# A change to a kernel

A Trainium2 kernel in raw Bass. Each change is traced through the code before it is run; then its result is given, and at the end why.

## The inputs

From the reference program:

~~~python
D_MODEL = 1024
BATCH = 1
SEQ = 256
DEPTH = 2
HEAD_DIM = 64
HEADS_PER_MIXER = 4
N_MIXERS = 4
N_HEADS = N_MIXERS * HEADS_PER_MIXER
MIX_WIDTH = N_HEADS * HEAD_DIM
QKV_WIDTH = 3 * HEADS_PER_MIXER * HEAD_DIM
Q_BLOCK = 128
IDX_HEADS = 8
IDX_DIM = 64
DSA_TOPK = 256
DILATED_PAIRS = ((128, 1), (512, 4), (2048, 16))
MOBA_BLOCK = 256
MOBA_TOPK = 3
N_ALIBI_MIXERS = 3
N_ALIBI_HEADS = N_ALIBI_MIXERS * HEADS_PER_MIXER
ALIBI_MAX_EXP = 8.0
N_IN = N_MIXERS * QKV_WIDTH + IDX_HEADS * IDX_DIM + IDX_DIM + IDX_HEADS
D_FF = 2816
N_EXPERTS = 8
TOP_K_EXPERTS = 2
D_FF_EXPERT = 3584
EXPERT_BLOCK = 128
NORM_EPS = 1e-6
ADA_INIT_SCALE = 0.5
kernel_name = "hybrid_sb_dsa_dilated_moba_moe_block"
_drawn_inputs = setup_inputs
def setup_inputs(seed: int = 0) -> dict:
    key = jax.random.key(seed)
    ks = jax.random.split(key, 17)
    n_dense = (DEPTH + 1) // 2
    n_moe = DEPTH // 2
    f32 = jnp.float32
    def nrm(k, shape, fan_in):
        return jax.random.normal(k, shape, f32) * fan_in ** -0.5
    def gain(k, shape):
        return 1.0 + 0.02 * jax.random.normal(k, shape, f32)
    return {
        'x': jax.random.normal(ks[0], (BATCH, SEQ, D_MODEL), f32),
        'c': jax.random.normal(ks[1], (BATCH, D_MODEL), f32),
        'w_ada': nrm(ks[2], (DEPTH, D_MODEL, 6 * D_MODEL), D_MODEL) * ADA_INIT_SCALE,
        'b_ada': 0.02 * jax.random.normal(ks[3], (DEPTH, 6 * D_MODEL), f32),
        'g_mix': gain(ks[4], (DEPTH, D_MODEL)),
        'w_in': nrm(ks[5], (DEPTH, D_MODEL, N_IN), D_MODEL),
        'g_heads': gain(ks[6], (DEPTH, N_HEADS, HEAD_DIM)),
        'w_out': nrm(ks[7], (DEPTH, MIX_WIDTH, D_MODEL), MIX_WIDTH),
        'g_ffn': gain(ks[8], (DEPTH, D_MODEL)),
        'w_ff_gate': nrm(ks[9], (n_dense, D_MODEL, D_FF), D_MODEL),
        'w_ff_up': nrm(ks[10], (n_dense, D_MODEL, D_FF), D_MODEL),
        'w_ff_down': nrm(ks[11], (n_dense, D_FF, D_MODEL), D_FF),
        'w_router': nrm(ks[12], (n_moe, D_MODEL, N_EXPERTS), D_MODEL),
        'w_exp_gate': nrm(ks[13], (n_moe, N_EXPERTS, D_MODEL, D_FF_EXPERT), D_MODEL),
        'w_exp_up': nrm(ks[14], (n_moe, N_EXPERTS, D_MODEL, D_FF_EXPERT), D_MODEL),
        'w_exp_down': nrm(ks[15], (n_moe, N_EXPERTS, D_FF_EXPERT, D_MODEL), D_FF_EXPERT),
        'g_final': gain(ks[16], (D_MODEL,)),
    }
def setup_inputs(seed=0):
    import zlib
    import numpy as np
    out = dict(_drawn_inputs(seed))
    spreads = {}
    factors = {'g_heads': 3.708, 'g_ffn': 3.318, 'g_final': 2.875}
    for name, (base, spread) in spreads.items():
        noise = np.random.default_rng([zlib.crc32(name.encode()), seed]).standard_normal(out[name].shape)
        drawn = base * np.exp(spread * noise) if base else spread * noise
        out[name] = jnp.asarray(drawn.astype(out[name].dtype))
    for name, factor in factors.items():
        out[name] = (out[name] * factor).astype(out[name].dtype)
    return out
~~~

## The kernel

This version passes the check below. Parts that the changes do not touch are left out, as marked.

~~~python
from contextlib import ExitStack
import numpy as np
import concourse.bass as bass
from concourse import mybir
F32 = mybir.dt.float32
I32 = mybir.dt.int32
U32 = mybir.dt.uint32
ALU = mybir.AluOpType
ACT = mybir.ActivationFunctionType
AX_X = mybir.AxisListType.X
P = 128
T = 256
D = 1024
KC = D // P
DEPTH = 2
HD = 64
NH = 4
MIX = 4
QKV = 3 * NH * HD
IH = 8
# ... lines 21 to 25 left out
CW = 512
# ... lines 27 to 37 left out
SQ = P + T
ALIBI = 12
C_IDENT, C_ONES = 0, P
C_FOLD = 2 * P
# ... lines 42 to 49 left out
STICK, SPARSE, DILATED, LOCAL = range(MIX)
SEQ = (STICK, DILATED, LOCAL, SPARSE)
SLOPE_NO = {SPARSE: 0, DILATED: 1, LOCAL: 2}
TOPK_STEPS = DSA_K // 8
def plan(l):
    late = iter(range(4, 10) if l == 0 else range(9, ADA))
    out = []
    def add(*steps):
        out.extend(steps)
# ... lines 59 to 68 left out
    def ada():
        add(*[("ada", i) for what, i in out if what == "sum" and ("ada", i) not in out])
    def head(n, lo, hi):
        if lo <= n < hi:
            add(("score", n))
        if lo <= n - 2 < hi:
            add(("turn", n - 2))
        if lo <= n - 3 < hi:
            add(("pv", n - 3))
            if (n - 3) % NH == NH - 1:
                add(("out", 1 + (n - 3) // NH))
    if l == 0:
        proj(0)
        ada_sum()
        proj(1, 2, 3)
    else:
        ada_sum()
# ... lines 86 to 91 stand in the diff
            proj(6 + t)
    ada_sum()
    proj(9, 10)
    ada()
# ... lines 96 to 129 left out
    ada()
    head(8, 0, B1)
    proj(22)
    head(9, 0, B1)
    ada_sum()
# ... lines 135 to 142 stand in the diff
    if g < 5:
        return ("idxq" if g < 4 else "idxkw", l, 0)
    s, t = divmod(g - 5, 5)
    return ("qk" if t < 4 else "v", l, SEQ[s])
def stream():
    out = [("ada", 0, i) for i in range(4)]
    for l in range(DEPTH):
        for what, n in PLANS[l]:
            key = {"proj": lambda: group_key(l, n), "sum": lambda: ("ada", l, n)}.get(what, lambda: None)()
# ... lines 152 to 154 left out
        if l == 0:
            rest = [("ada", 0, 10), ("ada", 0, 11)] + [("ada", 1, i) for i in range(9)]
# ... lines 157 to 162 left out
PLANS = [plan(l) for l in range(DEPTH)]
STREAM = stream()
BASE = len(STREAM)
SHIFT = -BASE % SLOTS
# ... lines 167 to 172 stand in the diff
    out = []
    while i < len(STREAM) and STREAM[i][0] == "ada":
        out.append(STREAM[i])
        i += 1
    return out
ADA_ORDER = [k for k in STREAM if k[0] == "ada"]
ADA_NO = {k: n for n, k in enumerate(ADA_ORDER)}
CAPS = (64, 96, 160)
UNITS = {1: [("half", 0)], 2: [("half", 0), ("quarter", 64)], 3: [("wide", 0), ("quarter", 128)],
# ... lines 182 to 210 left out
def build(nc, x, c, w_ada, b_ada, g_mix, w_in, g_heads, w_out, g_ffn, w_ff_gate, w_ff_up, w_ff_down,
          w_router, w_exp_gate, w_exp_up, w_exp_down, g_final, ctab_in, btab_in, out):
    with ExitStack() as ctx:
        def sb(name, shape, dt=F32):
            return ctx.enter_context(nc.sbuf_tensor(name, shape, dt))
        def sem(name):
            return ctx.enter_context(nc.semaphore(name))
# ... lines 218 to 220 left out
        xs = sb("xs", [P, 2, D])
        xn = sb("xn", [P, 2, D])
        hT = sb("hT", [P, KC, T])
# ... lines 224 to 232 left out
        st = sb("st", [P, 64])
# ... lines 234 to 241 left out
        qkT = part(2 * 4 * T).rearrange("p (b t n) -> p b t n", b=2, t=4)
# ... lines 243 to 246 left out
        sc = part(2 * SQ).rearrange("p (b n) -> p b n", b=2)
        selm = part(SQ)
        zb = part(NH * SQ).rearrange("p (h n) -> p h n", h=NH)
        eb = part(NH * SQ).rearrange("p (h n) -> p h n", h=NH)
        relu = zb[:, 0:2]
# ... lines 252 to 257 stand in the diff
        mn = part(24).rearrange("p (b h) -> p b h", b=2)
        den = part(24).rearrange("p (b h) -> p b h", b=2)
        rden = part(24).rearrange("p (b h) -> p b h", b=2)
        At.at = 0
# ... lines 262 to 264 left out
        ys = part(2 * D).rearrange("p (q n) -> p q n", q=2)
        yacc = part(2 * D).rearrange("p (b n) -> p b n", b=2)
# ... lines 267 to 300 left out
        def expert_of(eng, r, last=NE - 1):
# ... lines 302 to 306 left out
        gfin = bt[:, 0:3, :].rearrange("p a n -> p (a n)")[:, 0:D]
        bank = [ctx.enter_context(nc.psum_tensor(f"bank{i}", [P, CW], F32)) for i in range(8)]
        full = [sem(f"full{i}") for i in range(SLOTS)]
        s_const, s_const2 = sem("const_in"), sem("late_const_in")
        s_tab, s_x, s_rows = sem("tables_in"), sem("x_in"), sem("rows_in")
        s_wr, s_gfin, s_out = sem("router_in"), sem("gfinal_in"), sem("out_done")
        setup_t, setup_c = sem("setup_transposed"), sem("setup_copied")
# ... lines 314 to 319 stand in the diff
        is_p, is_a, is_v = sem("index_scores"), sem("index_relu"), sem("index_sum")
        z_p, z_v, sp_r = sem("stick_scores"), sem("stick_scores_copied"), sem("stick_softplus")
        ze_a = sem("stick_exp_ln")
        suf_p, stT_v, stA_a = sem("stick_suffix"), sem("stick_log_weights"), sem("stick_weights")
        s_p, n_v, e_a = sem("scores"), sem("biased_scores"), sem("exponentials")
        pt_p, pt_c = sem("weights_transposed"), sem("weights_copied")
        o_p, o_v = sem("mixer_output"), sem("mixer_output_copied")
        hr_v, hq_a, on_v = sem("head_square_sums"), sem("head_roots"), sem("heads_normed")
        wo_p, x_v = sem("mixed"), sem("x_updated")
        gu_p, sg_a, h_v, y_p = sem("gate_up"), sem("silu"), sem("hidden"), sem("ffn_out")
        lgt_p, lgt_v, wr_v = sem("router_parts"), sem("router_parts_copied"), sem("router_weights_spread")
        r_p, r_v, r_a, route_v = sem("router_product"), sem("router_step"), sem("router_exp"), sem("routed")
        sel_v, gat_p, xall_a, xsT_v = sem("one_hots"), sem("gathered"), sem("gathered_a"), sem("expert_tokens")
        full_g = [sem(f"gate_in{i}") for i in range(KP)]
        full_u = [sem(f"up_in{i}") for i in range(KP)]
        full_d = [sem(f"down_in{i}") for i in range(3)]
        g_used, u_used, d_used = sem("gate_pieces_used"), sem("up_pieces_used"), sem("down_pieces_used")
        eg_p, eu_p, esg_a, eh_v = sem("expert_gate"), sem("expert_up"), sem("expert_silu"), sem("expert_hidden")
        et_p, et_a, ey_p = sem("expert_hidden_t"), sem("expert_hidden_t_copied"), sem("expert_out")
        selg_v, sgt_p, sgt_a = sem("scatter_weights"), sem("scatter_transposed"), sem("scatter_matrix")
        ys_a, ys_v, sct_p = sem("expert_out_copied_a"), sem("expert_out_copied_v"), sem("scattered")
        yzero_v, yacc_v = sem("banks_cleared"), sem("y_summed")
        dv, fin_a, fin_v = sem("vector_chain"), sem("final_act"), sem("final_ready")
        ident = ct[:, C_IDENT:C_IDENT + P]
        ones = ct[:, C_ONES:C_ONES + P]
        fold = ct[:, C_FOLD:C_FOLD + 32]
# ... lines 346 to 353 left out
        def released(key):
            kind, l, i = key
            turn = SEQ.index(i) if kind in ("qk", "v") else 0
            return {"ada": (ada_p, ADA_NO.get(key, 0) + 1), "idxq": (proj_p, 25 * l + 4), "idxkw": (proj_p, 25 * l + 5),
# ... lines 358 to 360 left out
        def released_by(lo, hi):
            return [released(key) for key in STREAM[-SLOTS:] if PLACE[key][0] * KC * CW < hi
                    and (PLACE[key][0] + 1) * KC * CW > lo]
        def done(n, i):
            return i + 1 if i < ITEMS[n] - 1 else 4
        def share(n, i):
# ... lines 367 to 372 stand in the diff
            return (min(FF, (j + 1) * CW) - j * CW) // P
        block = ctx.enter_context(nc.Block())
        @block.sync
        def _(sp):
            def source(key):
                kind, l, i = key
                kview = lambda w, a, b: w[:, a:b].rearrange("(c p) n -> p c n", p=P)
                if kind == "ada":
                    return kview(w_ada[l], i * CW, (i + 1) * CW), slot(key, CW)
                if kind == "idxq":
                    return kview(w_in[l], MIX * QKV, MIX * QKV + CW), slot(key, CW)
# ... lines 384 to 397 left out
            def gate_bias(l, kind):
                a = (3 * kind + 2) * D
                sp.dma_start(gates[:, kind, :], b_ada[l:l + 1, a:a + D].to_broadcast([P, D])).then_inc(s_gbias, 16)
            later = [0, 1]
            def load(key):
                s, u = PLACE[key]
                n = STREAM.index(key)
                if n >= SLOTS:
                    old = STREAM[n - SLOTS]
                    sp.wait_ge(*released(old))
                    if later == [0, 1] and old[0] == "ffg" or later == [1] and old[:2] == ("idxq", 1):
                        kind = later.pop(0)
                        sp.wait_ge(x_v, 4 * kind + 4)
                        gate_bias(1, kind)
                src, dst = source(key)
                sp.dma_start(dst, src).then_inc(full[s], 16)
# ... lines 414 to 419 left out
            for n, key in enumerate(STREAM):
                load(key)
                if n == 1:
                    sp.dma_start(xs[:, :, :], x[0].rearrange("(b p) n -> p b n", p=P)).then_inc(s_x, 16)
# ... lines 424 to 438 left out
            for J in range(NE * ES):
# ... lines 440 to 462 left out
                sp.dma_start(ed[:, 6, :], rows_of(w_exp_down, j0 + 3 * P, P, 0, D)).then_inc(full_d[2], 16)
            sp.wait_ge(n_v, DEPTH * ALIBI)
            sp.dma_start(gfin, g_final.rearrange("(a n) -> a n", a=1).to_broadcast([P, D])).then_inc(s_gfin, 16)
            for b in range(2):
                sp.wait_ge(fin_v, b + 1)
                sp.dma_start(out[0, b * P:(b + 1) * P, :], xn[:, b, :]).then_inc(s_out, 16)
            sp.wait_ge(s_out, 32)
        @block.tensor
        def _(pe):
# ... lines 472 to 482 left out
            def ada_early(i):
# ... lines 484 to 486 left out
                for t in range(4):
                    last = mm(bank[2][:, t:t + 1], early[i % 2][:, t * P:(t + 1) * P], fold[:, 0:1], start=True, stop=True)
                last.then_inc(ada_p, 1)
            def ada(key):
# ... lines 491 to 495 left out
                else:
                    for q in range(4):
                        last = mm(bank[2][32 * q:32 * q + 32, 0:4], fold,
# ... lines 499 to 518 stand in the diff
                return bank[G % 2]
            pe.wait_ge(s_const, 16)
            pe.wait_ge(s_rows, 80)
            nc.tensor.transpose(bank[4][:, 0:P], rows[:, :], ident)
            nc.tensor.transpose(bank[4][:, P:P + 24], rows2[:, :], ident[0:24, 0:24]).then_inc(setup_t, 1)
# ... lines 524 to 532 left out
            for l in range(DEPTH):
# ... lines 534 to 536 left out
                def project(g):
                    key = group_key(l, g)
                    arrived(pe, key)
                    o = group(25 * l + g)
                    if key[0] == "idxkw":
                        w = slot(key, HD + IH)
# ... lines 543 to 552 stand in the diff
                            for k in range(KC):
                                last = mm(o[:, b * T:(b + 1) * T], hT[:, k, b * P:(b + 1) * P], w[:, k, :],
                                          start=(k == 0), stop=(k == KC - 1))
                    else:
                        w = slot(key, CW)
                        t = g if key[0] == "idxq" else (g - 5) % 5
                        for k in range(KC):
                            last = mm(o[:, 0:T], w[:, k, t * P:(t + 1) * P], hT[:, k, :], start=(k == 0), stop=(k == KC - 1))
                    last.then_inc(proj_p, 1)
                def half(h):
# ... lines 563 to 568 stand in the diff
                    if h >= 4:
                        pe.wait_ge(is_a, IH * l + h - 3)
                    o = bank[4 + h % 4]
                    mm(o[:, 0:P], iq[half(h), h // 2, 0:P], ik[half(h), 0:P], start=True, stop=True)
                    mm(o[:, P:SQ], iq[half(h), h // 2, P:T], ik[half(h), :], start=True, stop=True).then_inc(is_p, 1)
                def stick_scores(h):
                    pe.wait_ge(is_a, IH * l + 5 + h)
                    pe.wait_ge(proj_c, 25 * l + 9)
                    q, k = qkT[half(h), 0, h // 2, :], qkT[half(h), 0, 2 + h // 2, :]
                    mm(bank[4 + h][:, 0:T], k[:, 0:P], q, start=True, stop=True)
                    mm(bank[4 + h][:, T:SQ], k[:, P:T], q[:, P:T], start=True, stop=True).then_inc(z_p, 1)
                def stick_sums(h):
                    if h == 0 and l == 0:
                        pe.wait_ge(s_const2, 16)
                    pe.wait_ge(sp_r, NH * l + h + 1)
# ... lines 584 to 587 left out
                    mm(o[:, T:SQ], ct[:, C_NEGTRI:C_NEGTRI + P], eb[:, h, T:SQ], start=True, stop=True).then_inc(suf_p, 1)
                def pv(m, h, wt, o):
                    v = values(m)
                    mm(o[:, h * HD:(h + 1) * HD], wt[:, 0:P], v[:, 0, h * HD:(h + 1) * HD], start=True, stop=True)
                    dst = o[:, T + h * HD:T + (h + 1) * HD]
                    mm(dst, wt[:, P:T], v[:, 0, h * HD:(h + 1) * HD], start=True, stop=False)
                    return mm(dst, wt[:, T:SQ], v[:, 1, h * HD:(h + 1) * HD], start=False, stop=True)
                def out_bank(m):
                    if 4 * l + m:
                        pe.wait_ge(o_v, 4 * l + m)
                def stick_out():
                    pe.wait_ge(proj_c, 25 * l + 10)
                    for h in range(NH):
                        pe.wait_ge(stA_a, NH * l + h + 1)
                        if h == 0:
# ... lines 603 to 620 stand in the diff
                    if n >= 2:
                        pe.wait_ge(pt_c, N - 1)
                    for t in range(3):
                        last = nc.tensor.transpose(bank[6 + n % 2][:, t * P:(t + 1) * P],
                                                   ex[:, n % 2, t * P:(t + 1) * P], ident)
                    last.then_inc(pt_p, 1)
                def apply(n):
                    m, h = 1 + n // NH, n % NH
                    pe.wait_ge(pt_c, ALIBI * l + n + 1)
                    if h == 0:
                        pe.wait_ge(proj_c, 25 * l + 10 + 5 * m)
                        out_bank(m)
                    pv(m, h, pt[:, n % 2, :], bank[3]).then_inc(o_p, 1)
                for what, n in PLANS[l]:
                    if what == "proj":
# ... lines 636 to 641 stand in the diff
                        stick_scores(n)
                    elif what == "suf":
                        stick_sums(n)
# ... lines 645 to 651 stand in the diff
                        apply(n)
                turn(norm_no(l, 1))
                turned(norm_no(l, 1))
                for b in range(2):
                    for hf in range(2):
                        if b == 0:
                            arrived(pe, ("wout", l, hf))
                        w = slot(("wout", l, hf), CW)
                        for k in range(KC):
                            last = mm(bank[4 + 2 * hf + b][:, :], hT[:, k, b * P:(b + 1) * P], w[:, k, :],
# ... lines 662 to 702 left out
            for k in range(KC):
                g = k % 4
                last = mm(bank[0][32 * g:32 * g + 32, 0:T], wr4[:, k, :], hT[:, k, :],
# ... lines 706 to 708 left out
            for b in range(2):
                last = mm(bank[1][:, b * NE:(b + 1) * NE], lgT[:, b * P:(b + 1) * P], fold[:, 0:NE], start=True, stop=True)
            last.then_inc(r_p, 1)
            pe.wait_ge(sel_v, 1)
            mm(bank[1][:, 0:NE], ct[:, C_TRIU:C_TRIU + P], chosen[:, 0, :], start=True, stop=True)
            mm(bank[1][:, NE:2 * NE], ones, chosen[:, 0, :], start=True, stop=False)
# ... lines 715 to 722 stand in the diff
                                  sel[:, b, h * T:(h + 1) * T], start=(b == 0), stop=(b == 1))
                    if k % 2:
                        last.then_inc(gat_p, 1)
            def hidden(r, J, n, i, a, unit, c=0):
# ... lines 727 to 858 left out
            def scatter(r, n):
                tiles = range(2 if n > 2 else 1)
                for hf in range(2):
                    pe.wait_ge((ys_a, ys_v)[hf], r + 1)
# ... lines 863 to 874 left out
            with nc.Fori(0, NE, engines=PE, head_slot={PE[0]: 0}) as r:
                pe.wait_ge(xsT_v, r + 1)
                which = class_of(pe, r)
# ... lines 878 to 888 left out
        def _(ve):
            ts, tt, stt = nc.vector.tensor_scalar, nc.vector.tensor_tensor, nc.vector.scalar_tensor_tensor
            ttr = nc.vector.tensor_tensor_reduce
            count = {}
            def signal(ins, s):
                ins.then_inc(s, 1)
                count[s.name] = count.get(s.name, 0) + 1
            def own(s):
                ve.wait_ge(s, count[s.name])
            def then(ins):
                signal(ins, dv)
                own(dv)
# ... lines 901 to 944 left out
            def ada_take_all(keys):
                while taken[0] <= ADA_NO[keys[-1]]:
                    ada_take(ADA_ORDER[taken[0]])
                    taken[0] += 1
            def ada(keys, wait=True):
                for key in keys:
                    if ADA_NO[key]:
                        ada_take_all([ADA_ORDER[ADA_NO[key] - 1]])
                    ada_sum(key)
                if wait and keys:
                    ada_take_all(keys)
# ... lines 956 to 970 stand in the diff
                        w = which // 2
                        ins = ts(hT[:, k, :], src, acol[:, l, w, k:k + 1],
                                 mcol[:, l, 24 * w + k:24 * w + k + 1], ALU.mult, ALU.add)
                    signal(ins, tr_v)
            def add_to_x(kind, hf, b, n):
                tmp = zb.rearrange("p h n -> p (h n)")[:, (n % 2) * CW:(n % 2 + 1) * CW]
                own(ada_c)
                if count.get(x_v.name, 0) > 1:
                    ve.wait_ge(x_v, count[x_v.name] - 1)
                then(tt(tmp, bank[4 + 2 * hf + b][:, :], gates[:, kind, hf * CW:(hf + 1) * CW], ALU.mult))
                part = xs[:, b, hf * CW:(hf + 1) * CW]
                signal(tt(part, part, tmp, ALU.add), x_v)
# ... lines 983 to 996 left out
            def biased(l, n):
                N = ALIBI * l + n
                ve.wait_ge(s_p, N + 1)
                if N == 0:
                    ve.wait_ge(s_tab, 16)
                if n >= 2:
                    ve.wait_ge(e_a, N - 1)
# ... lines 1004 to 1010 left out
            def weights_out(l, n):
                ve.wait_ge(pt_p, ALIBI * l + n + 1)
# ... lines 1013 to 1015 left out
            def head_sums(m, o):
                own(o_v)
                then(tt(sq, o, o, ALU.mult))
                signal(nc.vector.tensor_reduce(st[:, 8:40].rearrange("p (b a) -> p b a", b=2)[:, :, m * NH:(m + 1) * NH],
                                               sq.rearrange("p b (a d) -> p b a d", d=HD), AX_X, ALU.add), hr_v)
            def mixer_out(l, s):
                m = SEQ[s]
                dst = xn[:, :, m * T:(m + 1) * T]
                ve.wait_ge(o_p, 13 * l + 1 + NH * s)
# ... lines 1025 to 1027 left out
                    return
                hh = slice(NH * (s - 1), NH * s)
                then(nc.vector.reciprocal(rden[:, :, hh], den[:, :, hh]))
                signal(tt(dst.rearrange("p b (h d) -> p b h d", h=NH),
# ... lines 1032 to 1037 stand in the diff
                    own(is_v)
                elif l == 0:
                    ve.wait_ge(s_const2, 16)
                before = sc[:, 0, :] if h else ct[:, C_CAUSAL:C_CAUSAL + SQ]
                r = relu[:, h % 2, :]
                stt(sc[:, 0, 0:P], r[:, 0:P], iw[:, 0, h:h + 1], before[:, 0:P], ALU.mult, ALU.add)
                signal(stt(sc[:, 0, P:SQ], r[:, P:SQ], iw[:, 1, h:h + 1], before[:, P:SQ], ALU.mult, ALU.add), is_v)
            def top8(t):
                if t == 0:
                    own(is_v)
                a, b = sc[:, t % 2, :], sc[:, 1 - t % 2, :]
                for lo, hi in ((0, P), (P, SQ)):
# ... lines 1050 to 1053 left out
            for l in range(DEPTH):
# ... lines 1055 to 1057 left out
                for what, n in PLANS[l]:
# ... lines 1059 to 1065 left out
                    elif what == "z":
                        ve.wait_ge(z_p, NH * l + n + 1)
# ... lines 1068 to 1072 left out
                    elif what == "sp":
                        own(z_v)
                        ve.wait_ge(ze_a, 3 * l + 3)
                        for h in range(NH):
                            signal(stt(eb[:, h, :], zb[:, h, :], 0.0, eb[:, h, :], ALU.max, ALU.add), sp_r)
                    elif what == "suf":
                        own(sp_r)
                        ve.wait_ge(suf_p, NH * l + n + 1)
                        signal(tt(zb[:, n, :], zb[:, n, :], bank[4 + n][:, 0:SQ], ALU.add), stT_v)
                    elif what == "score":
                        biased(l, n)
                    elif what == "turn":
# ... lines 1085 to 1097 stand in the diff
                    signal(nc.vector.tensor_copy(wr4.rearrange("p c (a e) -> p c a e", e=NE),
                                                 wr.unsqueeze(2).to_broadcast([P, KC, 4, NE])), wr_v)
                for n in range(4):
                    ve.wait_ge(wo_p, 4 * l + n + 1)
                    add_to_x(0, n % 2, n // 2, n)
                    if n == 2:
                        norm(2 * l + 1, 0)
                own(x_v)
                norm(2 * l + 1, 1)
                turned(norm_no(l, 2))
                if l == 0:
                    n = 0
                    for j in range(FJ):
                        if j >= 2:
                            ve.wait_ge(y_p, j - 1)
                        for t in range(ff_tiles(j)):
# ... lines 1114 to 1116 left out
                            if t % 2 == 0:
                                ada(ada_after(l, ("ffu", 0, j))[t // 2:t // 2 + 1], wait=False)
# ... lines 1119 to 1138 left out
            signal(tt(chosen, oh[:, :, 0, :], oh[:, :, 1, :], ALU.add), sel_v)
            signal(tt(gt[:, :, 0], top[:, :, 1], top[:, :, 0], ALU.subtract), r_v)
            own(sel_v)
# ... lines 1142 to 1146 left out
            for n in range(3):
                then(tt(first[:, n + 1, 4:12], first[:, n, 4:12], first[:, n, 4 - (1 << n):12 - (1 << n)], ALU.add))
            starts = first[:, 3, 4:12]
            then(tt(pos[:, :, 0:NE], cum, starts.unsqueeze(1).to_broadcast([P, 2, NE]), ALU.add))
# ... lines 1151 to 1169 stand in the diff
                then(stt(total, sums, float(cap), total, ALU.is_gt, ALU.add))
            signal(nc.vector.memset(route, 0.0), dv)
            signal(nc.vector.memset(pos[:, :, NE:NE + 1], 0.0), dv)
            signal(nc.vector.memset(gate[:, :, NE:NE + 1], 0.0), dv)
            own(dv)
            then(stt(rank[:, 0, :], total, float(2 * NE), ct[:, C_IOTA:C_IOTA + NE], ALU.mult, ALU.subtract))
            then(ts(rank[:, 0, 0:1], rank[:, 0, 0:1], float(10 * NE), None, ALU.add))
# ... lines 1177 to 1179 left out
            then(tt(rank[:, 1, :], rank[:, 1, :], rank[:, 0, :], ALU.add))
            then(ts(rank[:, 1, :], rank[:, 1, :], 1.0 / (2 * NE), None, ALU.mult))
# ... lines 1182 to 1224 left out
            def step(J, n):
                i = 0
                for kind, _ in UNITS[n]:
                    for c in range(2 if kind == "wide" else 1):
# ... lines 1229 to 1232 left out
                        tt(hs[rows_, i % 2, 0:n_], sg[rows_, i % 2, 0:n_], o[rows_, 0:n_], ALU.mult).then_inc(eh_v, share(n, i))
# ... lines 1234 to 1257 left out
            with ve.Fori(0, NE) as r:
                which = class_of(ve, r)
# ... lines 1260 to 1265 left out
                for hf in range(2):
                    for b in range(2):
                        ve.wait_ge(sct_p, 4 * r + 2 * hf + b + 1)
                        y_ = yacc[:, b, hf * CW:(hf + 1) * CW]
                        tt(y_, y_, bank[(2, 6)[hf] + b][:, :], ALU.add).then_inc(yacc_v, 1)
# ... lines 1271 to 1276 left out
            own(x_v)
            ve.wait_ge(s_gfin, 16)
            for b in range(2):
                ve.wait_ge(sq_r, 9 + b)
                then(nc.vector.reciprocal(st[:, 4 + b:5 + b], st[:, 2 + b:3 + b]))
                stt(xn[:, b, :], xs[:, b, :], st[:, 4 + b:5 + b], gfin, ALU.mult, ALU.mult).then_inc(fin_v, 1)
        @block.scalar
        def _(ae):
            act = nc.scalar.activation
            eps, one = epst[:, 0:1], epst[:, 1:2]
            def norm(no, x_ready):
# ... lines 1288 to 1304 stand in the diff
                        w = which // 2
                        ins = act(hT[:, k, :], src, ACT.Identity, scale=acol[:, l, w, k:k + 1],
                                  bias=mcol[:, l, 24 * w + k:24 * w + k + 1])
                    ins.then_inc(tr_a, 1)
            def copied(l, g):
                G = 25 * l + g
                o = bank[G % 2]
                ae.wait_ge(proj_p, G + 1)
                if g < 4:
# ... lines 1314 to 1321 stand in the diff
                        ins = act(vAB[:, s] if s < 2 else vCD[:, s - 2], o[:, :].rearrange("p (b n) -> p b n", b=2), ACT.Copy)
                    else:
                        ins = act(qkT[:, s % 2, t, :], o[:, 0:T], ACT.Copy,
                                  scale=1.0 if t >= 2 else (-0.125 if s else 0.125))
                ins.then_inc(proj_c, 1)
            def exps(l, n):
                N = ALIBI * l + n
                ae.wait_ge(n_v, N + 1)
                if n >= 2:
                    ae.wait_ge(pt_p, N - 1)
                act(ex[:, n % 2, 0:P], neg[:, n % 2, 0:P], ACT.Exp, bias=mn[:, 0, n:n + 1], scale=-1.0,
                    accum_out=den[:, 0, n:n + 1])
                act(ex[:, n % 2, P:SQ], neg[:, n % 2, P:SQ], ACT.Exp, bias=mn[:, 1, n:n + 1], scale=-1.0,
                    accum_out=den[:, 1, n:n + 1]).then_inc(e_a, 1)
# ... lines 1336 to 1342 stand in the diff
                        copied(l, n)
                    elif what == "is":
                        ae.wait_ge(is_p, IH * l + n + 1)
                        if n >= 2:
                            ae.wait_ge(is_v, IH * l + n - 1)
                        act(relu[:, n % 2, :], bank[4 + n % 4][:, 0:SQ], ACT.Relu).then_inc(is_a, 1)
                    elif what == "ln":
                        ae.wait_ge(z_v, NH * (l + 1))
                        act(eb[:, :, :], zb[:, :, :], ACT.Abs).then_inc(ze_a, 1)
                        ae.wait_ge(ze_a, 3 * l + 1)
                        act(eb[:, :, :], eb[:, :, :], ACT.Exp, scale=-1.0).then_inc(ze_a, 1)
                        ae.wait_ge(ze_a, 3 * l + 2)
                        act(eb[:, :, :], eb[:, :, :], ACT.Ln, bias=one).then_inc(ze_a, 1)
# ... lines 1356 to 1367 stand in the diff
                        ae.wait_ge(gu_p, n + 1)
                        if n >= 2:
                            ae.wait_ge(h_v, n - 1)
                        act(fsg[:, n % 2, :], bank[n % 2][:, 0:T], ACT.Silu).then_inc(sg_a, 1)
            ae.wait_ge(r_v, 1)
            act(gt[:, :, 1], gt[:, :, 0], ACT.Exp).then_inc(r_a, 1)
            for h in range(2):
                for g in (1, 3):
                    ae.wait_ge(gat_p, 4 * h + g + 1)
# ... lines 1377 to 1380 left out
            def silu(J, n, i):
                if i == ITEMS[n] - 1:
                    ae.wait_ge(g_used, 4 * J + 4)
                else:
                    ae.wait_ge(eg_p, 3 * J + (i + 1 if i < ITEMS[n] - 2 else 3))
# ... lines 1386 to 1392 left out
            def turned_hidden(J, n, i, u, c, o):
                kind = UNITS[n][u][0]
                ae.wait_ge(et_p, 4 * J + done(n, i))
# ... lines 1396 to 1427 left out
            def scatter_matrix(r, n):
                tiles = 2 if n > 2 else 1
                ae.wait_ge(sgt_p, r + 1)
                act(selgT[:, 0:tiles, :].rearrange("p q n -> p (q n)"), bank[1][:, 0:tiles * T], ACT.Copy).then_inc(sgt_a, 1)
            def expert_end(r, n):
                ae.wait_ge(d_used, 3 * ES * r + 3 * ES)
# ... lines 1434 to 1437 left out
                if n in (2, 3):
                    s0, q = (64, 0) if n == 2 else (0, 1)
                    for c in (0, 1):
                        ins = act(ys[s0:s0 + 32, q, c * T:(c + 1) * T], bank[6][32 * c:32 * c + 32, 0:T], ACT.Copy)
                elif n == 4:
                    ins = act(ys[:, 1, 0:CW], bank[6][:, :], ACT.Copy)
                ins.then_inc(ys_a, 1)
            ae.wait_ge(route_v, 1)
            with ae.Fori(0, NE) as r:
                which = class_of(ae, r)
                for n in range(1, 5):
                    with ae.If(which == n):
                        scatter_matrix(r, n)
# ... lines 1451 to 1457 stand in the diff
    names = ["x", "c", "w_ada", "b_ada", "g_mix", "w_in", "g_heads", "w_out", "g_ffn", "w_ff_gate", "w_ff_up",
             "w_ff_down", "w_router", "w_exp_gate", "w_exp_up", "w_exp_down", "g_final"]
    nc = bacc.Bacc("TRN2", target_bir_lowering=False, num_devices=1)
# ... lines 1461 to 1463 left out
    args.append(nc.dram_tensor("out", (1, T, D), F32, kind="ExternalOutput").ap())
# ... lines 1465 to 1467 left out
~~~

## The check

Each version is built for the chip and then run in the instruction-level simulator with its race detector on. The run must end, and the outputs must be finite and agree with the reference within bounds. A version can fail by a data race, a semaphore race, a deadlock, NaN or inf, wrong values, a read of memory that it has not written, or a refusal by the build. The simulator fills memory that was never written with NaN and refuses most reads of bytes that still belong to an earlier tile.

## Change 1, to the kernel above

~~~diff
--- before.py
+++ after.py
@@ -86,6 +86,7 @@
         proj(0, 1, 2, 3)
     ada()
     proj(4, 5)
+    add(("iw", 0))
     for t in range(4):
         add(("is", 2 * t), ("is", 2 * t + 1))
         if t < 3:
@@ -135,8 +136,11 @@
     proj(23)
     head(10, 0, B1)
     proj(24)
+    add(("roots", 0))
     ada()
     for n in range(B1, ALIBI + 3):
+        if n == ALIBI + 2:
+            add(("heads", 0))
         head(n, B1, ALIBI)
     return out
 def group_key(l, g):
@@ -167,6 +171,8 @@
 PLACE = {key: ((i + SHIFT) % SLOTS, (i + SHIFT) // SLOTS) for i, key in enumerate(STREAM)}
 FIRST_USE = {s: min(u for a, u in PLACE.values() if a == s) for s in range(SLOTS)}
 EARLY = 4
+LAST_HEADS = SEQ[-1]
+HEADS_ORDER = [m for m in range(MIX) if m != LAST_HEADS] + [LAST_HEADS]
 TURNS = (0, 1, 7, 2, 6, 3, 5, 4)
 def ada_after(l, at):
     i = STREAM.index(at) + 1
@@ -252,6 +258,7 @@
         neg = eb[:, 0:2]
         ex = eb[:, 2:4]
         pt = zb[:, 0:2]
+        iwT = zb[:, 2, 0:T]
         sq = zb[:, 2:4].rearrange("p h n -> p (h n)")[:, 0:2 * T].rearrange("p (b n) -> p b n", b=2)
         iw = part(16).rearrange("p (b h) -> p b h", b=2)
         v8 = part(8)
@@ -314,6 +321,7 @@
         cond_r = sem("cond_ready")
         row_p, row_c, s_gbias = sem("ada_rows"), sem("ada_rows_copied"), sem("gate_bias_in")
         acc_r, ada_p, ada_c = sem("ada_sums"), sem("ada_product"), sem("ada_copied")
+        iw_p = sem("index_weights")
         ss_r, sq_r, xn_r = sem("square_sums"), sem("root"), sem("xn_ready")
         tr_p, tr_v, tr_a = sem("transposed"), sem("transposed_copied_v"), sem("transposed_copied_a")
         proj_p, proj_c = sem("projected"), sem("projected_copied")
@@ -367,6 +375,12 @@
             return 1 if i < ITEMS[n] - 1 else 5 - ITEMS[n]
         def before_last(n, i):
             return 1 if i < ITEMS[n] - 2 else 5 - ITEMS[n]
+        def turn_bank(no, ch):
+            if no % 3 == 1 and ch == 2 * LAST_HEADS + 1:
+                return bank[0]
+            return bank[4 + ch // 2] if no % 3 == 1 or no == 0 else bank[(0, 1, 4, 6)[ch // 2]]
+        def roots_of(lo, hi):
+            return st[:, 8:40].rearrange("p (b a) -> p b a", b=2)[:, :, lo:hi]
         def norm_no(l, which):
             return 3 * l + which
         def ff_tiles(j):
@@ -499,20 +513,26 @@
                                   folded.rearrange("p (t q) -> p q t", q=4)[:, q, :], start=True, stop=True)
                 last.then_inc(ada_p, 1)
             def turn(no):
-                if no % 3 != 1:
-                    pe.wait_ge(xn_r, 4 * (no // 3) + 2 * (no % 3 == 2) + 2)
-                for g in range(4):
-                    if no % 3 == 1:
-                        pe.wait_ge(on_v, MIX * (no // 3) + g + 1)
-                    for cc in range(2):
-                        for b in range(2):
-                            ch = 2 * g + cc
-                            last = nc.tensor.transpose(bank[4 + g][:, cc * T + b * P:cc * T + (b + 1) * P],
-                                                       xn[:, b, ch * P:(ch + 1) * P], ident)
-                    last.then_inc(tr_p, 1)
+                l, which = no // 3, no % 3
+                for i in range(8):
+                    if which == 1:
+                        if i % 2 == 0:
+                            pe.wait_ge(on_v, MIX * l + i // 2 + 1)
+                        g, turns = HEADS_ORDER[i // 2], ((i % 2, 0), (i % 2, 1))
+                    else:
+                        b, g = divmod(i, 4)
+                        if g % 2 == 0:
+                            pe.wait_ge(xn_r, 8 * l + 4 * (which == 2) + 2 * b + g // 2 + 1)
+                        turns = ((0, b), (1, b))
+                    for cc, b in turns:
+                        ch = 2 * g + cc
+                        last = nc.tensor.transpose(turn_bank(no, ch)[:, cc * T + b * P:cc * T + (b + 1) * P],
+                                                   xn[:, b, ch * P:(ch + 1) * P], ident)
+                    if i % 2 if which == 1 else i >= 4:
+                        last.then_inc(tr_p, 1)
             def turned(no):
-                pe.wait_ge(tr_v, 4 * (no + 1))
-                pe.wait_ge(tr_a, 4 * (no + 1))
+                pe.wait_ge(tr_v, 4 * (no + 1) - (no + 2) // 3)
+                pe.wait_ge(tr_a, 4 * (no + 1) + (no + 2) // 3)
             def group(G):
                 if G >= 2:
                     pe.wait_ge(proj_c, G - 1)
@@ -543,10 +563,10 @@
                         for k in range(KC):
                             for half in (0, 64):
                                 mm(o[half:half + HD, 0:T], w[:, k, 0:HD], hT[:, k, :], start=(k == 0), stop=(k == KC - 1))
-                        for b in range(2):
-                            for k in range(KC):
-                                last = mm(o[:, T + b * IH:T + (b + 1) * IH], hT[:, k, b * P:(b + 1) * P],
-                                          w[:, k, HD:HD + IH], start=(k == 0), stop=(k == KC - 1))
+                        for k in range(KC):
+                            g_ = 32 * (k % 4)
+                            last = mm(o[g_:g_ + 32, T:2 * T], w[:, k, HD + IH - 32:HD + IH], hT[:, k, :],
+                                      start=(k < 4), stop=(k >= 4))
                     elif key[0] == "v":
                         w = slot(key, T)
                         for b in range(2):
@@ -563,6 +583,13 @@
                     return slice(HD * (h % 2), HD * (h % 2) + HD)
                 def values(s):
                     return vAB[:, s] if s < 2 else vCD[:, s - 2]
+                def index_weights():
+                    pe.wait_ge(proj_c, 25 * l + 5)
+                    out_bank(0)
+                    for b in range(2):
+                        last = mm(bank[3][:, b * IH:(b + 1) * IH], iwT[:, b * P:(b + 1) * P], fold[:, 32 - IH:32],
+                                  start=True, stop=True)
+                    last.then_inc(iw_p, 1)
                 def index_scores(h):
                     if h == 0:
                         pe.wait_ge(proj_c, 25 * l + 5)
@@ -603,18 +630,21 @@
                             out_bank(0)
                         last = pv(0, h, zb[:, h, :], bank[3])
                     last.then_inc(o_p, 1)
-                def score(n):
-                    m, h = 1 + n // NH, n % NH
-                    N = ALIBI * l + n
+                def scores(n):
+                    m = 1 + n // NH
                     pe.wait_ge(proj_c, 25 * l + 9 + 5 * m)
                     if n >= 2:
-                        pe.wait_ge(n_v, N - 1)
+                        pe.wait_ge(n_v, ALIBI * l + n)
                     else:
                         pe.wait_ge(stT_v, NH * (l + 1))
-                    o = bank[4 + n % 2]
-                    q, k = qkT[half(h), m % 2, h // 2, :], qkT[half(h), m % 2, 2 + h // 2, :]
-                    mm(o[:, 0:P], q[:, 0:P], k[:, 0:P], start=True, stop=True)
-                    mm(o[:, P:SQ], q[:, P:T], k, start=True, stop=True).then_inc(s_p, 1)
+                    for part_ in range(2):
+                        for h in (n % NH, n % NH + 1):
+                            o = bank[4 + h % 2]
+                            q, k = qkT[half(h), m % 2, h // 2, :], qkT[half(h), m % 2, 2 + h // 2, :]
+                            if part_:
+                                mm(o[:, P:SQ], q[:, P:T], k, start=True, stop=True).then_inc(s_p, 1)
+                            else:
+                                mm(o[:, 0:P], q[:, 0:P], k[:, 0:P], start=True, stop=True)
                 def turn_weights(n):
                     N = ALIBI * l + n
                     pe.wait_ge(e_a, N + 1)
@@ -636,6 +666,8 @@
                         project(n)
                     elif what == "ada":
                         ada(("ada", l, n))
+                    elif what == "iw":
+                        index_weights()
                     elif what == "is":
                         index_scores(n)
                     elif what == "z":
@@ -645,7 +677,8 @@
                     elif what == "pva":
                         stick_out()
                     elif what == "score":
-                        score(n)
+                        if n % 2 == 0:
+                            scores(n)
                     elif what == "turn":
                         turn_weights(n)
                     elif what == "pv":
@@ -715,8 +748,8 @@
             mm(bank[1][:, NE:2 * NE], ct[:, C_TRIU:C_TRIU + P], chosen[:, 1, :], start=False, stop=True)
             mm(bank[1][:, 2 * NE:3 * NE], ones, chosen[:, 0, :], start=True, stop=False)
             mm(bank[1][:, 2 * NE:3 * NE], ones, chosen[:, 1, :], start=False, stop=True).then_inc(r_p, 1)
-            pe.wait_ge(sel_v, 2)
             for h in range(2):
+                pe.wait_ge(sel_v, 2 + h)
                 for k in range(KC):
                     for b in range(2):
                         last = mm(bank[4 * h + k // 2][:, k % 2 * T:(k % 2 + 1) * T], xn[:, b, k * P:(k + 1) * P],
@@ -956,15 +989,17 @@
             def norm(no, b):
                 ve.wait_ge(sq_r, 2 * no + b + 1)
                 then(nc.vector.reciprocal(st[:, 4 + b:5 + b], st[:, 2 + b:3 + b]))
-                signal(ts(xn[:, b, :], xs[:, b, :], st[:, 4 + b:5 + b], None, ALU.mult), xn_r)
+                for hf in range(2):
+                    half = slice(hf * CW, (hf + 1) * CW)
+                    signal(ts(xn[:, b, half], xs[:, b, half], st[:, 4 + b:5 + b], None, ALU.mult), xn_r)
             def turned(no):
                 l, which = no // 3, no % 3
                 if which != 1:
                     own(ada_c)
-                for k in (0, 1, 4, 5):
+                for k in (0, 1, 2) if which == 1 else (0, 1, 4, 5):
                     g = k // 2
-                    ve.wait_ge(tr_p, 4 * no + g + 1)
-                    src = bank[4 + g][:, (k % 2) * T:(k % 2 + 1) * T]
+                    ve.wait_ge(tr_p, 4 * no + (HEADS_ORDER.index(g) if which == 1 else g) + 1)
+                    src = turn_bank(no, k)[:, (k % 2) * T:(k % 2 + 1) * T]
                     if which == 1:
                         ins = ts(hT[:, k, :], src, cols[:, 128 + 8 * l + k:129 + 8 * l + k], None, ALU.mult)
                     else:
@@ -1032,6 +1067,9 @@
                           bank[3][:, :].rearrange("p (b h d) -> p b h d", b=2, h=NH),
                           rden[:, :, hh].unsqueeze(3).to_broadcast([P, 2, NH, HD]), ALU.mult), o_v)
                 head_sums(m, dst)
+            def heads_normed(m):
+                o = xn[:, :, m * T:(m + 1) * T].rearrange("p b (a d) -> p b a d", d=HD)
+                signal(tt(o, o, roots_of(m * NH, (m + 1) * NH).unsqueeze(3).to_broadcast([P, 2, NH, HD]), ALU.mult), on_v)
             def index_sum(l, h):
                 ve.wait_ge(is_a, IH * l + h + 1)
                 if h:
@@ -1085,13 +1123,19 @@
                         weights_out(l, n)
                     elif what == "out":
                         mixer_out(l, n)
-                ada_take_all([("ada", 1, 11) if l else ("ada", 0, 9)])
-                ve.wait_ge(hq_a, l + 1)
-                then(nc.vector.reciprocal(st[:, 8:40], st[:, 8:40]))
-                for m in range(MIX):
-                    o = xn[:, :, m * T:(m + 1) * T].rearrange("p b (a d) -> p b a d", d=HD)
-                    roots = st[:, 8:40].rearrange("p (b a) -> p b a", b=2)[:, :, m * NH:(m + 1) * NH]
-                    signal(tt(o, o, roots.unsqueeze(3).to_broadcast([P, 2, NH, HD]), ALU.mult), on_v)
+                    elif what == "heads":
+                        ada_take_all([("ada", 1, 11) if l else ("ada", 0, 9)])
+                        ve.wait_ge(hq_a, 2 * l + 1)
+                        for lo, hi in ((0, LAST_HEADS), (LAST_HEADS + 1, MIX)):
+                            part_ = roots_of(lo * NH, hi * NH)
+                            signal(nc.vector.reciprocal(part_, part_), dv)
+                        own(dv)
+                        for m in HEADS_ORDER[:-1]:
+                            heads_normed(m)
+                ve.wait_ge(hq_a, 2 * l + 2)
+                last_ = roots_of(LAST_HEADS * NH, (LAST_HEADS + 1) * NH)
+                then(nc.vector.reciprocal(last_, last_))
+                heads_normed(LAST_HEADS)
                 turned(norm_no(l, 1))
                 if l:
                     ve.wait_ge(s_wr, 16)
@@ -1151,19 +1195,19 @@
             then(tt(at, oh, pos[:, :, 0:NE].unsqueeze(2).to_broadcast([P, 2, 2, NE]), ALU.mult))
             then(nc.vector.tensor_reduce(place[:, 0], at, AX_X, ALU.add))
             then(ts(place[:, 1], place[:, 0], -float(T), None, ALU.add))
-            for k in range(2):
-                for h in range(2):
+            for h in range(2):
+                for k in range(2):
                     for b in range(2):
                         dst, p_ = sel[:, b, h * T:(h + 1) * T], place[:, h, b, k:k + 1]
                         if k:
                             ins = stt(dst, slots, p_, dst, ALU.is_equal, ALU.add)
                         else:
                             ins = ts(dst, slots, p_, None, ALU.is_equal)
-                        if (h, b) != (1, 1) or k == 0:
+                        if (k, b) != (1, 1):
                             signal(ins, dv)
-                if k == 0:
-                    own(dv)
-            signal(ins, sel_v)
+                    if k == 0:
+                        own(dv)
+                signal(ins, sel_v)
             signal(tt(pos[:, :, 0:NE], cum, chosen, ALU.mult), dv)
             then(ts(total, sums, float(CAPS[0]), 1.0, ALU.is_gt, ALU.add))
             for cap in CAPS[1:]:
@@ -1288,17 +1332,21 @@
                 if no in (2, 4):
                     act(st[:, 5 + no // 2:6 + no // 2], epst[:, 1:2], ACT.Sqrt)
                 for b in range(2):
-                    x_ready(b)
-                    act(xn[:, b, :], xs[:, b, :], ACT.Square, accum_out=st[:, b:b + 1]).then_inc(ss_r, 1)
-                    ae.wait_ge(ss_r, 2 * no + b + 1)
-                    act(st[:, 2 + b:3 + b], st[:, b:b + 1], ACT.Sqrt, bias=eps, scale=1.0 / D).then_inc(sq_r, 1)
+                    x_ready(2 * b)
+                    act(xn[:, b, 0:CW], xs[:, b, 0:CW], ACT.Square, accum_out=st[:, 40 + b:41 + b]).then_inc(ss_r, 1)
+                    ae.wait_ge(ss_r, 6 * no + 3 * b + 1)
+                    act(st[:, 42 + b:43 + b], st[:, 40 + b:41 + b], ACT.Identity, bias=eps, scale=1.0 / D).then_inc(ss_r, 1)
+                    x_ready(2 * b + 1)
+                    act(xn[:, b, CW:D], xs[:, b, CW:D], ACT.Square, accum_out=st[:, b:b + 1]).then_inc(ss_r, 1)
+                    ae.wait_ge(ss_r, 6 * no + 3 * b + 3)
+                    act(st[:, 2 + b:3 + b], st[:, b:b + 1], ACT.Sqrt, bias=st[:, 42 + b:43 + b], scale=1.0 / D).then_inc(sq_r, 1)
             def turned(no, scales):
                 l, which = no // 3, no % 3
                 ae.wait_ge(ada_c, ADA_NO[scales] + 1)
-                for k in (2, 3, 6, 7):
+                for k in (4, 5, 6, 7, 3) if which == 1 else (2, 3, 6, 7):
                     g = k // 2
-                    ae.wait_ge(tr_p, 4 * no + g + 1)
-                    src = bank[4 + g][:, (k % 2) * T:(k % 2 + 1) * T]
+                    ae.wait_ge(tr_p, 4 * no + (HEADS_ORDER.index(g) if which == 1 else g) + 1)
+                    src = turn_bank(no, k)[:, (k % 2) * T:(k % 2 + 1) * T]
                     if which == 1:
                         ins = act(hT[:, k, :], src, ACT.Copy, scale=cols[:, 128 + 8 * l + k:129 + 8 * l + k])
                     else:
@@ -1314,8 +1362,7 @@
                     ins = act(iq[:, g, :], o[:, 0:T], ACT.Copy)
                 elif g == 4:
                     act(ik, o[:, 0:T], ACT.Copy)
-                    ins = act(iw.rearrange("p b h -> p (b h)"), o[:, T:T + 2 * IH], ACT.Copy,
-                              scale=float(HD ** -0.5 * IH ** -0.5))
+                    ins = act(iwT, o[:, T:2 * T], ACT.Copy)
                 else:
                     s, t = divmod(g - 5, 5)
                     if t == 4:
@@ -1336,7 +1383,7 @@
             ae.wait_ge(setup_c, 1)
             act(cond[:, :], cols[:, 144:152], ACT.Silu).then_inc(cond_r, 1)
             for l in range(DEPTH):
-                norm(2 * l, (lambda b: ae.wait_ge(x_v, 6 + 2 * b)) if l else (lambda b: ae.wait_ge(s_x, 16)))
+                norm(2 * l, (lambda i: ae.wait_ge(x_v, 5 + i)) if l else (lambda i: ae.wait_ge(s_x, 16)))
                 turned(norm_no(l, 0), ("ada", l, 3))
                 for what, n in PLANS[l]:
                     if what == "proj":
@@ -1356,12 +1403,23 @@
                     elif what == "suf":
                         ae.wait_ge(stT_v, NH * l + n + 1)
                         act(zb[:, n, :], zb[:, n, :], ACT.Exp).then_inc(stA_a, 1)
+                    elif what == "iw":
+                        ae.wait_ge(iw_p, l + 1)
+                        act(iw.rearrange("p b h -> p (b h)"), bank[3][:, 0:2 * IH], ACT.Copy,
+                            scale=float(HD ** -0.5 * IH ** -0.5))
+                    elif what == "roots":
+                        ae.wait_ge(hr_v, MIX * l + 3)
+                        for lo, hi in ((0, LAST_HEADS), (LAST_HEADS + 1, MIX)):
+                            part_ = roots_of(lo * NH, hi * NH)
+                            ins = act(part_, part_, ACT.Sqrt, bias=eps, scale=1.0 / HD)
+                        ins.then_inc(hq_a, 1)
                     elif what == "score":
                         exps(l, n)
                 ae.wait_ge(hr_v, MIX * (l + 1))
-                act(st[:, 8:40], st[:, 8:40], ACT.Sqrt, bias=eps, scale=1.0 / HD).then_inc(hq_a, 1)
+                last_ = roots_of(LAST_HEADS * NH, (LAST_HEADS + 1) * NH)
+                act(last_, last_, ACT.Sqrt, bias=eps, scale=1.0 / HD).then_inc(hq_a, 1)
                 turned(norm_no(l, 1), ("ada", l, 9))
-                norm(2 * l + 1, lambda b: ae.wait_ge(x_v, 8 * l + 2 + 2 * b))
+                norm(2 * l + 1, lambda i: ae.wait_ge(x_v, 8 * l + 1 + i))
                 turned(norm_no(l, 2), ("ada", l, 9))
                 if l == 0:
                     for n in range(FF // P):
@@ -1451,7 +1509,7 @@
                         with ae.Fori(0, ES) as s:
                             step(r * ES + s, n)
                         expert_end(r, n)
-            norm(4, lambda b: ae.wait_ge(x_v, 13 + b))
+            norm(4, lambda i: ae.wait_ge(x_v, 13 + i // 2))
 def kernel(**inputs):
     import concourse.bacc as bacc
     from concourse.bass_utils import run_bass_kernel_spmd
~~~

### Trace

1. The diff in order.
 - Plan: adds the steps `("iw",0)`, `("roots",0)` and `("heads",0)`.
 - Constants: `LAST_HEADS`, `HEADS_ORDER`.
 - Buffers and semaphores: `iwT = zb[:,2,0:T]`, semaphore `iw_p`, helpers `turn_bank` and `roots_of`.
 - PE: `turn` and `turned` reworked over new banks; idxkw projected in four quadrants; `index_weights` into bank 3; `scores` in pairs; gather waits `sel_v` per half.
 - DVE: `norm` in halves; `turned` takes k 0,1,2 for which==1; `heads_normed`; one-hot loops swapped.
 - ACT: `norm` in halves with st 40..43; `turned` takes 4,5,6,7,3; iwT copy, iw scale, roots split.

2. Index weights, values. `start=(k < 4), stop=(k >= 4)`, with `g_ = 32*(k%4)`: k=0 opens partitions 0-31, k=3 opens 96-127, and k=4 adds to quadrant 0. Does a start damage ik in columns 0:T of the same bank? The ik groups have finished by then, and per the Trainium skill's PSUM page a first matmul clears bits over bank × quadrant, not data. The weight slice is columns 40..72 of a 72-wide slot, so its rows 24..31 are the iw columns. `fold[:, 24:32]` picks those rows from each quadrant and sums the four. Output is [token, b*8+h], the layout iw had. All 128 partitions of `o[:, T:2*T]` are written before `act(iwT, ...)`.

3. Index weights, order. PE waits `proj_c` 25l+5, which is the g=4 copy. ACT waits `iw_p` l+1, then writes iw ahead of its first `is` step, and DVE reads iw only after `is_a`. Does iwT overlap anything live? relu is zb rows 0 and 1. The tmp of `add_to_x` reaches flat 1024 and covers row 2's first 256 columns (768..1024), but at l=1 ACT has passed `x_v` 8 by then. The DVE stick copy into zb follows `z_p`, issued by PE after `index_weights`, and matmuls complete in order. Bank 3: `out_bank(0)` waits `o_v` 4 at l=1. `stick_out` overwrites bank 3 only after `stA_a`, which ACT raises after its iw read. Closed.

4. `scores`. Called for n=0: waits `stT_v`, so banks 4 and 5 are both drained by the suffix reads. n=2: `n_v` 12l+2, meaning biased 0 and 1 are done, one from each bank. n=10: `n_v` 12l+10. Increments of `s_p` come for n and then n+1, matching DVE's N+1. Even pairs stay inside one mixer (n%4 is 0 or 2), so one `proj_c` wait serves both. Could it deadlock? At n=4 PE needs biased(3); that needs `s_p` 4, already issued with pair 2, and `e_a` 2, exps(1), which needs no transpose. At n=10, biased(9) needs exps(7), which needs `turn_weights(5)`, issued at head(7). No cycle.

5. `turn` for which==1. HEADS_ORDER = [0,2,3,1]. Banks: 4 (ch 0,1), 6 (4,5), 7 (6,7), 5 (ch 2), and bank 0 columns 256:512 for ch 3. The condition parses as `(i % 2) if which == 1 else (i >= 4)`, giving four `tr_p` increments either way. DVE's k=2 and ACT's k=3 both wait index 3, the fourth increment, but read banks 5 and 0, so they do not collide. Is bank 0 still being copied out? `apply` at m=3 waited `proj_c` 25l+25, the last projection copy. Banks 4 to 7 were last read by DVE for biased 11 and weights 11, at head(11) and head(13), both ahead of `heads` at head(14) and so ahead of `on_v`. Closed.

6. `turn` otherwise. no=0 keeps banks 4..7. no=2, 3, 5 use banks 0, 1, 4, 6. Are 4 and 6 free at b=0? The mix output for b=0 lies in banks 4 and 6 (`4+2*hf+b`), and `xn_r` follows a norm that needed both x updates of b=0. Banks 5 and 7 are left alone until b=1. Waits: `8*l + 4*(which==2) + 2*b + g//2 + 1`; at no=5, b=1, g=2 that is 16, and DVE signals four per norm over four norms, 16. For no=3 the order of the FFN updates is in a left-out part; the old `x_v` waits, 6+2b, show b=0 first. That hf comes first within b is not printed for the FFN.

7. `turned` counts. DVE per turn: 4,3,4,4,3,4; ACT: 4,5,4,4,5,4. After no=1 PE wants tr_v 7 and tr_a 9; after no=5, 22 and 26. `(no+2)//3` gives 0,1,1,1,2,2, so the sums agree.

8. ACT norm. `ss_r` rises three per b: 6no+3b+1 guards the Identity; 6no+3b+3 guards the Sqrt and includes the Identity. Root is sqrt(sum2/D + sum1/D + eps), correct. Columns 40..43 are past the heads' 8:40 and inside 64; another user of them would lie in lines left out. x waits: l=0 mix 1..4, FFN 5..8, l=1 mix 9..12, final 13 + i//2 giving 13,13,14,14, the old bounds.

9. Heads. `roots` on ACT waits `hr_v` 4l+3; the third sum comes at out 2, emitted by head(10) when n-3=7, before `roots`, if B1 is 8 (its value is left out; the loop from B1 to ALIBI+3 and `head(10, 0, B1)` fit it). Sparse sums are the fourth, so the two ranges 0:1 and 2:4 are exactly the ready mixers. DVE waits `hq_a` 2l+1, inverts both ranges with `own(dv)`, and raises `on_v` three times. Could the moved `ada_take_all` starve? The plan's `ada()` precedes the loop on PE as well, and ada sums precede that. The last mixer waits `hq_a` 2l+2 after `hr_v` 4(l+1). In-place xn writes follow `head_sums`, which waited on its square. ACT's writes and DVE's reduce touch different columns.

10. One-hots. h=0: k=0 for b=0,1 signals dv, then own; k=1, b=0 signals dv, and b=1 carries `sel_v` to 2. h=1 ends at 3. PE waits 2 and then 3. Each stt adds to its own completed dst.

11. Unknown plan steps fall through the printed elif chains, and `stream()` ends its table with a None default. One extra semaphore is small against the 256 on the core, of which some are reserved.

12. Nothing traced leads to a failure. The riskiest new access is the no=2/3/5 transpose into banks 4 and 6 while banks 5 and 7 still hold sums; `pe.wait_ge(xn_r, ...)` per half closes it. What remains uncertain is left-out uses of st 40..43 and of bank 3. The forecast is a pass.

Verdict before the run: it passes the check (chance of passing: 80 in 100).

### Result

The version passed the check. It also gave the right result on a Trainium2 chip.

## Why change 1 passed

A near version failed with a data race:

~~~text
PsumBankConflict: PSUM bank conflict (core 0): DVE READ(bank6) and the earlier Activation READ(bank6) both use PSUM bank 6, partitions 0-31, and nothing orders them: the earlier instruction is Activation instruction #83 and engine DVE is only synchronized with Activation instructions through #82.
Prior Instruction I-6273 : ACT Activation wait:S[transposed]>=6 out=[dt.float32@hT_set+1280:[[2048, 128], [1, 256]]] in=[dt.float32@bank6_set+256:[[512, 128], [1, 256]], 0, dt.float32@cols_set+133:[[152, 128], [1, 1]], 0] func=ActivationFunctionType.Copy  update:S[transposed_copied_a]++1
[cut]
~~~

From that version to this one:

~~~diff
--- before.py
+++ after.py
@@ -376,6 +376,8 @@
         def before_last(n, i):
             return 1 if i < ITEMS[n] - 2 else 5 - ITEMS[n]
-        def turn_bank(no, g):
-            return bank[4 + g] if no % 3 == 1 or no == 0 else bank[(0, 1, 4, 6)[g]]
+        def turn_bank(no, ch):
+            if no % 3 == 1 and ch == 2 * LAST_HEADS + 1:
+                return bank[0]
+            return bank[4 + ch // 2] if no % 3 == 1 or no == 0 else bank[(0, 1, 4, 6)[ch // 2]]
         def roots_of(lo, hi):
             return st[:, 8:40].rearrange("p (b a) -> p b a", b=2)[:, :, lo:hi]
@@ -525,11 +527,11 @@
                     for cc, b in turns:
                         ch = 2 * g + cc
-                        last = nc.tensor.transpose(turn_bank(no, g)[:, cc * T + b * P:cc * T + (b + 1) * P],
+                        last = nc.tensor.transpose(turn_bank(no, ch)[:, cc * T + b * P:cc * T + (b + 1) * P],
                                                    xn[:, b, ch * P:(ch + 1) * P], ident)
                     if i % 2 if which == 1 else i >= 4:
                         last.then_inc(tr_p, 1)
             def turned(no):
-                pe.wait_ge(tr_v, 4 * (no + 1))
-                pe.wait_ge(tr_a, 4 * (no + 1))
+                pe.wait_ge(tr_v, 4 * (no + 1) - (no + 2) // 3)
+                pe.wait_ge(tr_a, 4 * (no + 1) + (no + 2) // 3)
             def group(G):
                 if G >= 2:
@@ -995,8 +997,8 @@
                 if which != 1:
                     own(ada_c)
-                for k in (0, 1, 4, 2) if which == 1 else (0, 1, 4, 5):
+                for k in (0, 1, 2) if which == 1 else (0, 1, 4, 5):
                     g = k // 2
                     ve.wait_ge(tr_p, 4 * no + (HEADS_ORDER.index(g) if which == 1 else g) + 1)
-                    src = turn_bank(no, g)[:, (k % 2) * T:(k % 2 + 1) * T]
+                    src = turn_bank(no, k)[:, (k % 2) * T:(k % 2 + 1) * T]
                     if which == 1:
                         ins = ts(hT[:, k, :], src, cols[:, 128 + 8 * l + k:129 + 8 * l + k], None, ALU.mult)
@@ -1342,8 +1344,8 @@
                 l, which = no // 3, no % 3
                 ae.wait_ge(ada_c, ADA_NO[scales] + 1)
-                for k in (5, 6, 7, 3) if which == 1 else (2, 3, 6, 7):
+                for k in (4, 5, 6, 7, 3) if which == 1 else (2, 3, 6, 7):
                     g = k // 2
                     ae.wait_ge(tr_p, 4 * no + (HEADS_ORDER.index(g) if which == 1 else g) + 1)
-                    src = turn_bank(no, g)[:, (k % 2) * T:(k % 2 + 1) * T]
+                    src = turn_bank(no, k)[:, (k % 2) * T:(k % 2 + 1) * T]
                     if which == 1:
                         ins = act(hT[:, k, :], src, ACT.Copy, scale=cols[:, 128 + 8 * l + k:129 + 8 * l + k])
~~~

The place most easily broken is the head-norm evacuation, `which == 1`, where DVE and Activation both empty transposed chunks with no wait between them. A bank must therefore have one reader. In the passing version DVE takes `(0, 1, 2)` from banks 4, 4, 5, and Activation takes `(4, 5, 6, 7, 3)` from banks 6, 6, 7, 7, 0. `turn_bank` moves chunk 3 to `bank[0]`, whose last projection copy `apply` has already awaited.

The near version gave DVE `(0, 1, 4, 2)` and Activation `(5, 6, 7, 3)`. Chunks 4 and 5 share bank 6, and both engines wait for the same count, 4 + 1 + 1 = 6. The printed Activation instruction is chunk 5 at l = 0: wait 6, `hT_set+1280` = 5 × 256, `bank6_set+256`, `cols_set+133`. The DVE instruction is not named; it is likely the read of chunk 4. Chunks 2 and 3 would also have shared bank 5 (not run).

The deciding rule is in the message and the PSUM skill page alike: two engines may not access one bank × quadrant at once, reads against reads included.

The kernel before the change was safe because `(0, 1, 4, 5)` and `(2, 3, 6, 7)` split by whole banks. With unequal counts, `turned` on PE must wait for 7 and 9 after no = 1, and it does.

The trace in hindsight. The forecast was right. Step 5 decided it, with its bank list and its check that chunks 2 and 3 lie in banks 5 and 0; step 7's counts 22 and 26 recount correctly. Step 5 never states that banks 4, 6 and 7 each have one reader, which is what the near version broke at bank 6.

Step 6 is false in "Banks 5 and 7 are left alone until b=1": turns 2, 3 and 5 use only banks 0, 1, 4 and 6, for both b.

Steps 6, 8 and 9 leaned on left-out lines: the FFN update order, other uses of st columns 40 to 43, and B1. Step 12 left open other uses of bank 3. The pass shows no fault from any of these in the checked run.

To carry over. When a change redistributes PSUM evacuation between DVE and Activation, list for each bank which engine reads it, because two unordered reads of one bank and quadrant conflict even at disjoint columns. If the shares become unequal, recount the completion waits as well.
